# A change to a kernel

A Trainium2 kernel in raw Bass. Each change is traced through the code before it is run; then its result is given, and at the end why.

## The inputs

From the reference program:

~~~python
D_MODEL = 1024
BATCH = 1
SEQ = 1024
DEPTH = 2
SSM_HEADS = 16
SSM_HEAD_DIM = 64
SSM_INNER = SSM_HEADS * SSM_HEAD_DIM
SSM_GROUPS = 2
SSM_STATE = 128
SSM_CONV = 5
SSM_CHUNK = 128
SSM_XBC = SSM_INNER + 2 * SSM_GROUPS * SSM_STATE
POOL_WIDTH = D_MODEL
POOL_WINDOWS = (2, 4, 8, 16)
POOL_GROUP = POOL_WIDTH // len(POOL_WINDOWS)
EVEN_IN = SSM_INNER + SSM_XBC + 2 * SSM_HEADS + POOL_WIDTH
EVEN_MIX = SSM_INNER + POOL_WIDTH
ATT_HEADS = 8
ATT_HEAD_DIM = 64
ATT_BLOCK = 128
REL_BUCKETS = 32
REL_MAX_DIST = 128
FF = 2816
FF_CONV = 3
EPS = 1e-6
N_EVEN = (DEPTH + 1) // 2
N_ODD = DEPTH // 2
kernel_name = 'hybrid_ssd_pool_diffattn_encoder'
~~~

The reference program's inputs, by name, type and shape:

~~~text
x: float32 [1, 1024, 1024]
c: float32 [1, 1024]
norm_g: float32 [2, 4, 1024]
w_ada: float32 [2, 1024, 6144]
b_ada: float32 [2, 6144]
e_w_in: float32 [1, 1024, 3616]
e_conv_w: float32 [1, 5, 1536]
e_conv_b: float32 [1, 1536]
e_dt_bias: float32 [1, 2, 16]
e_a_log: float32 [1, 2, 16]
e_d_skip: float32 [1, 16]
e_ssm_norm: float32 [1, 1024]
e_pool_w: float32 [1, 4, 256, 256]
e_pool_scale: float32 [1, 1024]
e_w_out: float32 [1, 2048, 1024]
o_w_qkv: float32 [1, 1024, 3072]
o_lam_q1: float32 [1, 64]
o_lam_k1: float32 [1, 64]
o_lam_q2: float32 [1, 64]
o_lam_k2: float32 [1, 64]
o_subln: float32 [1, 128]
o_w_o: float32 [1, 1024, 1024]
rel_table: float32 [32, 8]
f_w_up: float32 [2, 1024, 5632]
f_conv_w: float32 [2, 3, 2816]
f_conv_b: float32 [2, 2816]
f_w_down: float32 [2, 2816, 1024]
~~~

## The kernel

This version passes the check below. Parts that the changes do not touch are left out, as marked.

~~~python
from contextlib import ExitStack
import numpy as np
import concourse.bass as bass
from concourse import mybir
P = 128
SEQ = 1024
D = 1024
KT = D // P
CH = SEQ // P
HALF = 512
SSM_HEADS, SSM_HEAD_DIM, SSM_GROUPS, SSM_STATE = 16, 64, 2, 128
HPG = SSM_HEADS // SSM_GROUPS
# ... lines 13 to 25 left out
P_BADA, P_C, P_SSMN, P_PSC, P_SUBLN = 0, 96, 104, 112, 120
P_NG, P_CW = 0, 64
P_FCW, P_FCB, P_CB = 0, 66, 110
U_DT, U_U, U_XS, U_Z = 0, 1, 9, 21
U_OUTB, U_OUTA = 29, 37
U_FFN0, U_ATT, U_WO, U_FFN1 = 45, 111, 135, 143
U_END = 209
ADA_START, ADA_XS, ADA_Z, ADA_END = 8, 24, 34, 48
ADA_PE, ADA_POOL, ADA_DVE = (0, 1, 4), (2, 6), (3, 5, 7)
ADA_IN_XS = (1, 1, 1, 1, 1, 0, 1, 1, 1, 1, 1, 0)
def build(nc, io, out):
    ctx = ExitStack()
    with ctx:
        base = (nc.sbuf_base + 31) // 32 * 32
        KB = 1024
        def at(name, kb, shape, dt=F32):
            return nc.alloc_sbuf_tensor_at(name, shape, dt, offset=base + int(kb * KB))
        def sem(name):
            return ctx.enter_context(nc.semaphore(name))
# ... lines 45 to 51 left out
        AR = 120
# ... lines 53 to 61 left out
        xbc = at("xbc_T", AR, [P, 12, SEQ])
        ada_w = at("ada_w", AR + 48, [P, 2, 8, 256])
        ada_w0 = at("ada_w_first", 32, [P, ADA_START // 2, 8, 512])
        CPW = 1028
        cp = at("conv_in", AR + 64, [P, 2, CPW])
# ... lines 67 to 75 left out
        MS = AR + 82
        ident = at("ident", MS, [P, P])
        ones = at("ones", MS + 0.5, [P, P])
# ... lines 79 to 87 left out
        ada_r = [at("ada_part0", AR + 80.25, [P, 256]), at("ada_part1", MS + 4.25, [P, 256])]
        nlam = at("neg_lam", MS + 3.9375, [P, 8])
        NR = ADA_END - ADA_START
# ... lines 91 to 95 left out
        pG = ctx.enter_context(nc.psum_tensor("psum_gemm", [P, 2, 1024], F32))
        pM = ctx.enter_context(nc.psum_tensor("psum_misc", [P, 2, 1024], F32))
        def scratch(name, shape):
            return nc.dram_tensor(name, shape, F32, kind="Internal").ap()
        z_dram = scratch("z_scratch", [KT, P, SEQ])
# ... lines 101 to 108 left out
        s_xsp = sem("x_moved")
        X_OUT, X_BACK = 32, 48
        s_loaded = [sem("w_loaded0"), sem("w_loaded1")]
        s_hi, s_lo, s_used = sem("w_hi_done"), sem("w_lo_done"), sem("w_used")
# ... lines 113 to 122 left out
        s_adaL, s_mods = [sem("ada_loaded0"), sem("ada_loaded1")], sem("mods_done")
        s_adaP, s_adaV, s_apc, s_avc = (sem("ada_batch_pool"), sem("ada_batch_dve"), sem("ada_step_pool"),
                                        sem("ada_step_dve"))
        s_red = sem("ada_part_summed")
# ... lines 127 to 136 left out
        s_evin = [sem("inproj_evacuated0"), sem("inproj_evacuated1")]
        s_win, s_edge, s_pg = sem("window_sums"), sem("edges_done"), sem("pool_g_done")
        s_ypm, s_ype = sem("yp_product"), sem("yp_evacuated")
        s_yps = [sem("yp_saved0"), sem("yp_saved1")]
        s_dts = sem("dt_saved")
        s_cch, s_conv, s_silu = sem("conv_step"), sem("conv_done"), sem("silu_done")
        s_zs = [sem("z_saved0"), sem("z_saved1")]
# ... lines 144 to 177 left out
        def barrier(eng, who):
            phases[who] = phases.get(who, 0) + 1
            eng.drain().then_inc(s_phase, 1)
            eng.wait_ge(s_phase, 4 * phases[who])
# ... lines 182 to 274 left out
        def residual(who, eng, e, g, a=None, u=None):
# ... lines 276 to 312 left out
        def norm(who, eng, e, src, a, b, between=None, after_first=None):
# ... lines 314 to 457 left out
        def sp_program(sp):
# ... lines 459 to 496 left out
            for u in range(0, U_OUTB):
# ... lines 498 to 503 left out
                if U_XS <= u + 1 < U_Z and not ADA_IN_XS[u + 1 - U_XS]:
                    q = (u + 1 - U_XS) // 6 * 4
                    sp.dma_start(x_dram[q:q + 4].rearrange("k p s -> p k s"), X[:, q:q + 4]).then_inc(s_xsp, 16)
            stream_rest(sp)
        def stream_rest(sp):
# ... lines 509 to 516 left out
            for v in range(3 * ATT_HEADS):
                if v == 2:
                    load_first(sp, 4, U_ATT, [unit_src(wq, 0, 8, c * P, P) for c in (8, 0)])
                if v == 4:
                    sp.wait_ge(s_resV, res_v(4, KT - 1))
                    sp.dma_start(x_dram.rearrange("k p s -> p k s"), X[:]).then_inc(s_xsp, 16)
                h, j = v // 3, v % 3
                load_unit(sp, U_ATT + v, 0, unit_src(wq, 0, 8, (h + 8 * (1, 0, 2)[j]) * P, P))
            for j in range(8):
                if j == 4:
                    sp.wait_ge(s_xsp, X_BACK + 16)
                    sp.wait_ge(s_ol, 2 * KT)
                    sp.dma_start(X[:], x_dram.rearrange("k p s -> p k s")).then_inc(s_xsp, 16)
# ... lines 530 to 556 left out
        def setup_pool(pool):
            pool.memset(ident[:], 0.0).then_inc(s_ident, 1)
            pool.memset(ones[:], 1.0).then_inc(s_ident, 1)
# ... lines 560 to 564 left out
            pool.memset(pick[:, NR - 1:NR], 1.0).then_inc(s_ident, 1)
# ... lines 566 to 574 left out
        def setup_pe(pe):
# ... lines 576 to 581 left out
            pe.matmul(pG[:, 0, 0:2], ones[0:64, :], lamv[0:64, 4:6], start=True, stop=True).then_inc(s_f, 1)
# ... lines 583 to 602 left out
        def setup_act(act):
            act.wait_ge(s_parC, 4)
            act.activation(cs_c[:], par[:, 0, P_C:P_C + 8], ACT.Silu).then_inc(s_cs, 1)
            act.wait_ge(s_f, 1)
            act.activation(nlam[:, 1:3], pG[:, 0, 0:2], ACT.Exp).then_inc(s_lexp, 1)
# ... lines 608 to 633 left out
        def ada_direct_pe(pe, b):
# ... lines 635 to 639 left out
            last.then_inc(s_red, 1)
# ... lines 641 to 649 left out
        def first_mods_dve(dve):
# ... lines 651 to 654 left out
            dve.wait_ge(s_red, ADA_START)
            dve.wait_ge(s_parC, 4)
            dve.tensor_tensor(mods[:, 0:16], pM[:, 1, 512:528], par[:, 0, 0:16], ALU.add).then_inc(s_mods, 1)
            dve.wait_ge(s_mods, 1)
            scale_coef(dve, 0, 0)
            dve.wait_ge(s_small, 1)
        def scale_coef(dve, layer, half):
            m = mods[:, layer * 48 + half * 24 + 8:layer * 48 + half * 24 + 16]
            g = par[:, 1, P_NG + layer * 32 + half * 16:P_NG + layer * 32 + half * 16 + 8]
            dve.scalar_tensor_tensor(coef[:, layer * 4 + half * 2], m, 1.0, g, ALU.add, ALU.mult).then_inc(s_small, 1)
# ... lines 665 to 668 left out
        def ev_in_wait(pe, q, i=0):
            if q >= 2:
                pe.wait_ge(s_evin[q % 2], q // 2 + i)
        def inproj_pe(pe):
            def unit(u, hook=None):
                pe.wait_ge(s_lo, u + 1)
                ev_in_wait(pe, u)
                gemm_tile(pe, u, pG[:, u % 2], rh=Hh, rl=Hl, k_wait=hook).then_inc(s_used, 1)
            def pool_product(n):
                pe.wait_ge(s_pg, 2 * (n + 1))
                g = 3 - n
                for m in range(2):
                    for n in range(2):
                        q = 4 * (3 - g) + 2 * m + n
                        if q >= 3:
                            pe.wait_ge(s_ype, q - 2)
# ... lines 685 to 689 left out
            def hook_of(u):
                def hook(k):
                    if k == 4:
                        for b in ada_of(u - 2)[0 if U_XS <= u - 2 < U_Z else 1:]:
                            ada_pe(pe, b)
                    if k == 5 and u == U_XS:
                        pool_product(3)
# ... lines 697 to 702 stand in the diff
            for u in range(1, U_XS):
                unit(u, hook=hook_of(u))
                if u == 3:
                    pe.wait_ge(s_pconst, 32)
                if u >= 3 and u % 2 == 1:
                    pool_product((u - 3) // 2)
            for u in range(U_XS, U_OUTB):
                unit(u, hook=hook_of(u))
            for b in ada_of(U_OUTB - 2)[1:]:
                ada_pe(pe, b)
        def inproj_act(act):
            act.wait_ge(s_used, 1)
            act.activation(dt_row[96:128, :], pG[96:128, 0, :], ACT.Copy).then_inc(s_evin[0], 1)
            split_hi(act, 2)
            def yp_evac(q):
# ... lines 718 to 722 left out
                act.activation(t[:, m, n * HALF:(n + 1) * HALF],
                               pM[:, (q % 3) // 2, (q % 3) % 2 * HALF:(q % 3) % 2 * HALF + HALF], ACT.Copy,
                               scale=par[:, 0, P_PSC + 2 * g + m:P_PSC + 2 * g + m + 1]).then_inc(s_ype, 1)
            act.wait_ge(s_init, 4)
            for j in range(8):
                u = U_U + j
                act.wait_ge(s_used, u + 1)
# ... lines 730 to 732 left out
                act.activation(up[:, j % 2, 8:8 + SEQ], pG[:, u % 2], ACT.Copy).then_inc(s_evin[u % 2], 1)
# ... lines 734 to 738 left out
            def silu(j):
# ... lines 740 to 742 left out
                act.activation(xbc[:, j], ca[:, j % 2], ACT.Silu).then_inc(s_silu, 1)
            for j in range(12):
                u, s = U_XS + j, j % 2
                act.wait_ge(s_used, u + 1)
                split_hi(act, u + 2)
                act.activation(cp[:, s, 2:2 + SEQ], pG[:, u % 2], ACT.Copy).then_inc(s_evin[u % 2], 1)
                act.wait_ge(s_evin[u % 2], u // 2 + 1)
                if j >= 2:
                    act.wait_ge(s_silu, j - 1)
                else:
                    act.wait_ge(s_yps[s], 48)
                act.activation(ca[:, s], cp[:, s, 0:SEQ], ACT.Identity, bias=par[:, 2, P_CB + j:P_CB + j + 1],
                               scale=par[:, 1, P_CW + j:P_CW + j + 1]).then_inc(s_tap, 1)
                if j:
                    silu(j - 1)
# ... lines 758 to 770 stand in the diff
                dve.memset(up[:, s, 8 + SEQ:UPW], 0.0).then_inc(s_init, 1)
                dve.memset(cp[:, s, 0:2], 0.0).then_inc(s_init, 1)
                dve.memset(cp[:, s, 2 + SEQ:CPW], 0.0).then_inc(s_init, 1)
            dve.wait_ge(s_init, 8)
# ... lines 775 to 778 left out
            for j in range(8):
# ... lines 780 to 793 left out
                dve.scalar_tensor_tensor(pg[:, s], w[:, s, 8:8 + SEQ], 1.0 / POOL_WINDOWS[g],
                                         up[:, s, 8:8 + SEQ], ALU.mult, ALU.subtract).then_inc(s_pg, 1)
                for b in ada_of(u)[1 if j >= 4 else 2:]:
                    ada_dve(dve, b)
            for j in range(12):
# ... lines 799 to 801 left out
                for k in range(1, 5):
                    if k > 1:
                        dve.wait_ge(s_cch, 3 * j + k - 1)
                    dve.scalar_tensor_tensor(ca[:, s], cp[:, s, k:k + SEQ], par[:, 1, P_CW + k * 12 + j:P_CW + k * 12 + j + 1],
                                             ca[:, s], ALU.mult, ALU.add).then_inc(s_cch if k < 4 else s_conv, 1)
# ... lines 807 to 817 stand in the diff
            pool.dma_start(dt_dram, dt_row[96:128, :]).then_inc(s_dts, 16)
            adds = 0
            for j in range(8):
                u, s, g = U_U + j, j % 2, 3 - j // 2
                pool.wait_ge(s_evin[u % 2], u // 2 + 1)
                if j >= 2:
                    pool.wait_ge(s_pg, j - 1)
                for lv, (src, dst, off, lo, hi) in enumerate(((up, ta, None, 1, 1040), (ta, tb, 1, 2, 1039),
# ... lines 826 to 830 left out
                    pool.tensor_tensor(dst[:, s, lo:hi], src[:, s, l:l + n], src[:, s, r:r + n], ALU.add
                                       ).then_inc(s_win, 1)
                    adds += 1
                if u >= 3 and u % 2 == 1:
                    yp_save(pool, (u - 3) // 2)
            yp_save(pool, 3)
# ... lines 837 to 843 stand in the diff
            pool.wait_ge(s_dts, 48)
        def yp_save(pool, n):
            for m in range(2):
                pool.wait_ge(s_ype, 4 * n + 2 * m + 2)
# ... lines 848 to 850 left out
        def load_tiles(pool, dst, dram, n=KT):
            for part, (k0, k1) in enumerate(((0, LOAD_A), (LOAD_A, n))):
                pool.dma_start(dst[:, k0:k1], dram[k0:k1].rearrange("k p s -> p k s")).then_inc(s_ypl[part], 16)
# ... lines 854 to 856 left out
        def mods_pe(pe):
            pe.wait_ge(s_mods, 2)
            for m in range(2):
                mm = pe.transpose(pM[:, 1, m * NR:(m + 1) * NR], ada_r[1][0:NR, m * P:(m + 1) * P], ident[0:NR, 0:NR])
            mm.then_inc(s_red, 1)
        def mods_dve(dve):
            dve.wait_ge(s_red, ADA_END + 1)
            for m in range(2):
                dve.tensor_tensor(mods[:, 16:96].rearrange("p (r m) -> p r m", m=2)[:, :, m], pM[:, 1, m * NR:(m + 1) * NR],
                                  par[:, 0, 16:96].rearrange("p (r m) -> p r m", m=2)[:, :, m], ALU.add).then_inc(s_mods, 1)
            dve.wait_ge(s_mods, 4)
            for l in range(2):
                for h in range(2):
                    if (l, h) != (0, 0):
                        scale_coef(dve, l, h)
                    gate_coef(dve, l, h)
            def shift(n):
                o = SHIFTS[n][0] * 48 + SHIFTS[n][1] * 8
                return mods[:, o:o + 8]
            for n in range(len(SHIFTS)):
                dve.tensor_copy(bhl[:, n, :, 0], shift(n)).then_inc(s_small, 1)
            dve.wait_ge(s_small, 8 + len(SHIFTS))
            for n in range(len(SHIFTS)):
                dve.tensor_tensor(bhl[:, n, :, 1], shift(n), bhl[:, n, :, 0].bitcast(F32), ALU.subtract).then_inc(s_small, 1)
        xS = at("x_S", 0, [P, CH, 1024])
        yS = at("y_S", AR, [P, CH, 1024])
        BS = at("B_S", AR + 48, [P, CH, 256])
        Gm = at("G_scores", AR + 56, [P, 2, SEQ])
        tri = at("tri", AR + 64, [P, 2, P])
# ... lines 886 to 888 left out
        T2 = at("cs_rows", AR + 68, [64, SEQ], F32R)
        csb = at("exp_bias", AR + 72, [P, CH, 32])
        dtT = at("dt_T", AR + 73, [32, SEQ])
        sel = at("sel", AR + 77, [64, 32])
        selR = at("sel_r", AR + 77.25, [64, 32], F32R)
        dskip = at("d_skip", AR + 77.5, [P, 16])
        dtb = at("dt_bias", AR + 77.625, [P, 32])
# ... lines 896 to 910 stand in the diff
        tmp = at("off_tmp", AR + 56, [P, 2, 1024])
        st = at("state", AR + 68, [P, 2, 1024])
        yp_in = at("yp_in", 64, [P, KT, SEQ])
        zT = at("z_T", 0, [P, KT, SEQ])
        acc_o = at("acc_out", AR + 64, [P, SEQ])
        s_sdl, s_sc = sem("ssd_loaded"), sem("ssd_consts")
        s_xst, s_xsc = [sem("xs_T0"), sem("xs_T1")], [sem("xs_copied0"), sem("xs_copied1")]
        s_bt, s_bc = sem("B_transposed"), sem("B_copied")
        s_sp, s_spe, s_cs2, s_csc = (sem("softplus_steps"), sem("softplus_exp"),
                                                  sem("cumsum_done"), sem("cumsum_copied"))
        s_ex, s_T2h, s_T2l = (sem("decays_exp"), sem("cs_rows_hi"),
# ... lines 922 to 925 left out
        s_xw, s_Sp, s_st, s_off, s_tmp, s_yacc = ([sem("xw0"), sem("xw1")], [sem("S0"), sem("S1")],
                                                  [sem("st0"), sem("st1")], [sem("off0"), sem("off1")],
                                                  [sem("offtmp0"), sem("offtmp1")], sem("y_accumulated"))
        s_std2 = [sem("st_decayed0"), sem("st_decayed1")]
# ... lines 930 to 941 stand in the diff
            pool.wait_ge(s_sc, 3)
            for d in range(2):
                pool.affine_select(out=tri[:, d], in_=tri[:, d], compare_op=ALU.is_ge, fill=0.0, base=-d,
                                   pattern=[[1, P]], channel_multiplier=-1).then_inc(s_sc, 1)
            for d, sg in ((0, 1), (1, -1)):
                pool.affine_select(out=mask[:, d], in_=mask[:, d], compare_op=ALU.is_ge, fill=MASKED, base=0,
                                   pattern=[[sg, P]], channel_multiplier=-sg).then_inc(s_sc, 1)
            n = 7
            for half in range(2):
                for d in range(2):
                    pool.wait_ge(s_sc, n)
                    pool.affine_select(out=sel[:, 16 * d:16 * d + 16], in_=sel[:, 16 * d:16 * d + 16],
                                       compare_op=ALU.not_equal, fill=1.0 - 2.0 * d, base=-16 * d - 32 * half,
                                       pattern=[[-1, 16]], channel_multiplier=1).then_inc(s_sc, 1)
                    n += 1
            pool.wait_ge(s_sc, n)
            pool.tensor_copy(maskR[:], mask[:]).then_inc(s_sc, 1)
# ... lines 959 to 1035 stand in the diff
            then(dve.tensor_tensor(z, e, z2, ALU.mult))
            then(dve.tensor_tensor(z2, z, z, ALU.mult))
            then(dve.tensor_scalar(p, z2, 1.0 / 15, None, ALU.mult))
            for k in (13, 11, 9, 7, 5, 3):
                then(dve.scalar_tensor_tensor(p, p, 1.0 / k, z2, ALU.add, ALU.mult))
            then(dve.scalar_tensor_tensor(p, p, 1.0, z, ALU.add, ALU.mult))
            then(dve.tensor_scalar(r, v, 0.0, None, ALU.max))
            then(dve.scalar_tensor_tensor(dtS[:].rearrange("p c h -> p (c h)"), p, 2.0, r, ALU.mult, ALU.add))
# ... lines 1044 to 1091 stand in the diff
                    for n in range(2):
# ... lines 1093 to 1105 stand in the diff
                    act.wait_ge(s_dif[d], h + 1)
                    for c in range(CH):
                        last = act.activation(E_[:, h % 2, d, c * P:(c + 1) * P], pG[:, d, c * P:(c + 1) * P], ACT.Exp,
# ... lines 1109 to 1114 stand in the diff
            pool.dma_start(skew_dram, skew).then_inc(s_fs, 16)
        def diag_dve(dve):
            def evac(h):
                dve.wait_ge(s_y, h + 1)
# ... lines 1119 to 1130 stand in the diff
            for h in range(SSM_HEADS - 4, SSM_HEADS):
                evac(h)
        def heads_of(t, c, d):
            return t[:, c, 16 * d:16 * d + 16].rearrange("p (h o) -> p h o", o=1).to_broadcast([P, 16, 64])
# ... lines 1135 to 1138 left out
        def off_pe(pe):
            def outb_half(j, part):
                u = U_OUTB + j
                if part == 0:
# ... lines 1143 to 1146 left out
                mm = gemm_tile(pe, u, outb_ps(j), rh=Hh, rl=Hl, ks=range(4 * part, 4 * part + 4), k_wait=kw)
                if part == 1:
                    mm.then_inc(s_used, 1)
# ... lines 1150 to 1173 left out
        def off_act(act):
            for k in range(KT):
                if k in (0, LOAD_A):
                    act.wait_ge(s_ypl[k > 0], 16)
                act.activation(Hh[:, k], yp_in[:, k], ACT.Copy).then_inc(s_oh, 1)
            for j in range(8):
                act.wait_ge(s_used, U_OUTB + j + 1)
# ... lines 1181 to 1183 left out
                act.activation(acc_o[:], outb_ps(j), ACT.Copy).then_inc(s_evb, 1)
        def off_pool(pool):
            n = [0]
            def acc(t, d):
# ... lines 1188 to 1191 left out
                pool.tensor_tensor(yS[:, c], yS[:, c], tmp[:, d], ALU.add).then_inc(s_yacc, 1)
# ... lines 1193 to 1215 left out
        def off_dve(dve):
            def yp_lo(k):
                dve.wait_ge(s_oh, k + 1)
                dve.tensor_tensor(Hl[:, k], yp_in[:, k], Hh[:, k].bitcast(F32), ALU.subtract).then_inc(s_ol, 1)
            for t in range(CH):
                for d in range(2):
# ... lines 1222 to 1233 left out
                    if 1 <= t < CH - 1:
# ... lines 1235 to 1239 left out
                        dve.tensor_tensor(st[:, d], st[:, d], pG[:, 0], ALU.add).then_inc(s_st[d], 1)
# ... lines 1241 to 1250 left out
        def outa_pe(pe):
# ... lines 1252 to 1262 left out
            def unit(j, ks):
                mm = gemm_tile(pe, U_OUTA + j, outa_ps(j), rh=Hh, rl=Hl, ks=ks)
                if ks[-1] == KT - 1:
                    mm.then_inc(s_used, 1)
# ... lines 1267 to 1291 left out
        def outa_act(act):
            act.wait_ge(s_used, U_OUTA)
            for k in range(KT):
                act.wait_ge(s_yz, k + 1)
                act.activation(Hh[:, k], O[:, k], ACT.Copy, scale=ssm_norm(k)).then_inc(s_nh, 1)
# ... lines 1297 to 1300 left out
            act.dma_start(X[:], x_dram.rearrange("k p s -> p k s")).then_inc(s_xsp, 16)
            split_hi(act, U_OUTA + 3)
            act.wait_ge(s_R, 2)
            act.activation(row_f[:], pM[:, 1], ACT.Copy).then_inc(s_rowc, 1)
            def ready(j):
                act.wait_ge(s_used, U_OUTA + j + 1)
# ... lines 1307 to 1310 left out
        def outa_dve(dve):
# ... lines 1312 to 1322 left out
            def square(k):
# ... lines 1324 to 1326 left out
                dve.tensor_tensor(sq_sum[:], sq_sum[:], zT[:, k], ALU.add).then_inc(s_addV, 1)
# ... lines 1328 to 1339 left out
            for j in range(8):
                dve.wait_ge(s_used, U_OUTA + j + 1)
# ... lines 1342 to 1345 left out
                dve.tensor_tensor(O[:, j], O[:, j], acc_in[:, j], ALU.add).then_inc(s_eva, 1)
# ... lines 1347 to 1723 left out
        def att_act(act):
# ... lines 1725 to 1762 left out
            def o_std(h):
                act.wait_ge(s_osq, CH * (h + 1))
                act.activation(o_sd[:, h % 2], o_ss[:, h % 2], ACT.Sqrt, bias=eps[:, 0:1], scale=1.0 / P).then_inc(s_osd, 1)
            def v_hi(h):
                act.wait_ge(s_vT, h + 1)
                if h == 0:
                    act.wait_ge(s_xsp, X_BACK + 16)
                act.activation(v_hl[:, h % 2, :, 0], pG[:, 1].rearrange("p (c e) -> p c e", c=CH), ACT.Copy
                               ).then_inc(s_vh, 1)
            def o_copy(h):
                act.wait_ge(s_oT, h + 1)
                act.activation(v_t[:], pG[:, 1], ACT.Copy, scale=nlam[:, 4:5]).then_inc(s_oe, 1)
# ... lines 1775 to 1811 left out
        def o_hi(act, k):
            act.wait_ge(s_ord[k == 6], 16)
            act.activation(Hh[:, k], o_raw[:, k], ACT.Copy).then_inc(s_oh, 1)
        def att_dve(dve):
            def kq_lo(h, j, n):
# ... lines 1817 to 1819 left out
                dve.scalar_tensor_tensor(qk[h % 2][i + 1][:, c], bank(h, j, n), (1.0, -ATT_DH ** -0.5)[j],
                                         qk[h % 2][i][:, c].bitcast(F32), ALU.mult, ALU.subtract).then_inc(s_kql, 1)
# ... lines 1822 to 1846 left out
            def a_lo(g):
                dve.wait_ge(s_aTh, g + 1)
                dve.tensor_tensor(aT[:, g % 2, 1], pG[:, 1].rearrange("p (c q) -> p c q", c=CH),
                                  aT[:, g % 2, 0].bitcast(F32), ALU.subtract).then_inc(s_aTl, 1)
            def o_sum(g):
# ... lines 1852 to 1855 left out
                dve.scalar_tensor_tensor(o_t[:, h % 2, b], pG[:, 0, 256 * i:256 * i + P], inv[:, g % 8, 0:1], o_p[:, i],
                                         ALU.mult, ALU.add).then_inc(s_on, 1)
# ... lines 1858 to 1860 left out
            def v_lo(h):
                dve.wait_ge(s_vh, h + 1)
                dve.tensor_tensor(v_hl[:, h % 2, :, 1], pG[:, 1].rearrange("p (c e) -> p c e", c=CH),
                                  v_hl[:, h % 2, :, 0].bitcast(F32), ALU.subtract).then_inc(s_vl, 1)
            for j in range(2):
                dve.wait_ge(s_kqh, 2 * j + 2)
                i = (2, 0)[j]
                dve.scalar_tensor_tensor(qk[0][i + 1][:], t_kq[j][:], c_in[:, j:j + 1], qk[0][i][:].bitcast(F32), ALU.add,
                                         ALU.subtract).then_inc(s_kql, 2)
# ... lines 1870 to 1896 left out
        def o_lo(dve, k):
            dve.wait_ge(s_oh, KT + k + 1)
            dve.tensor_tensor(Hl[:, k], o_raw[:, k], Hh[:, k].bitcast(F32), ALU.subtract).then_inc(s_ol, 1)
        def att_pool(pool):
# ... lines 1901 to 1905 left out
            pool.wait_ge(s_used, U_ATT)
            load_strip(0)
            load_strip(1)
            for h in range(ATT_HEADS):
# ... lines 1910 to 1919 left out
                if h == 5:
                    pool.wait_ge(s_used, U_WO)
# ... lines 1922 to 1927 left out
        def wo_pe(pe):
# ... lines 1929 to 1942 left out
            unit(0, range(LAST, KT)).then_inc(s_used, 1)
            for j in range(1, 8):
                unit(j, range(KT)).then_inc(s_used, 1)
        def wo_act(act):
            act.wait_ge(s_oT, ATT_HEADS)
            act.activation(Hh[:, LAST], pG[:, 1], ACT.Copy, scale=nlam[:, 4:5]).then_inc(s_oh, 1)
            def ready(j):
                act.wait_ge(s_used, U_WO + j + 1)
# ... lines 1951 to 1953 left out
        def wo_dve(dve):
# ... lines 1955 to 1957 left out
            for j in range(8):
                dve.wait_ge(s_used, U_WO + j + 1)
# ... lines 1960 to 1965 left out
        def out_pe(pe):
            for j in range(KT):
# ... lines 1968 to 1970 left out
                for c in range(CH):
                    last = pe.transpose(pG[:, j % 2, c * P:(c + 1) * P], X[:, j, c * P:(c + 1) * P], ident[:])
                last.then_inc(s_xT, 1)
        def out_act(act):
            for j in range(KT):
                act.wait_ge(s_xT, KT + j + 1)
                act.activation(ost[:, :, j * P:(j + 1) * P], pG[:, j % 2].rearrange("p (c q) -> p c q", c=CH), ACT.Copy
# ... lines 1978 to 1984 left out
        def program(who, e):
            def do(fs):
                if fs.get(who):
                    fs[who](e)
            do(dict(pool=setup_pool, pe=setup_pe, act=setup_act, dve=setup_dve))
# ... lines 1990 to 1999 stand in the diff
            do(dict(pool=outa_pool, pe=outa_pe, act=outa_act, dve=outa_dve))
            if who == "dve":
                ffn_pads_dve(e, 0)
                e.wait_ge(s_xsp, X_BACK)
            residual(who, e, 2, lambda k: coef[:, 1, k:k + 1], a_of(2), U_FFN0)
            do(dict(pe=lambda e: ffn_first_pe(e, 0, U_FFN0)))
            do(dict(act=lambda e: ffn_early_act(e, 0, U_FFN0), dve=lambda e: ffn_first_dve(e, 0, U_FFN0)))
            norm(who, e, 3, X, a_of(2), mod_of(0, 3),
                 after_first=dict(act=lambda e: ffn_first_act(e, 0, U_FFN0)).get(who))
            do(dict(pe=lambda e: ffn_pe(e, 0, U_FFN0), act=lambda e: ffn_act(e, 0, U_FFN0),
                    dve=lambda e: ffn_dve(e, 0, U_FFN0)))
            residual(who, e, 4, lambda k: coef[:, 3, k:k + 1], a_of(4), U_ATT)
            do(dict(pe=att_first_pe))
            do(dict(act=att_early_act, dve=att_early_dve))
            norm(who, e, 5, X, a_of(4), mod_of(1, 0), after_first=dict(act=att_first_act, dve=att_first_dve).get(who))
            do(dict(pool=att_pool, pe=att_pe, act=att_act, dve=att_dve))
            do(dict(pe=wo_pe, act=wo_act, dve=wo_dve))
            if who == "dve":
                e.wait_ge(s_xsp, X_BACK + 32)
# ... lines 2019 to 2075 left out
~~~

## The check

Each version is built for the chip and then run in the instruction-level simulator with its race detector on. The run must end, and the outputs must be finite and agree with the reference within bounds. A version can fail by a data race, a semaphore race, a deadlock, NaN or inf, wrong values, a read of memory that it has not written, or a refusal by the build. The simulator fills memory that was never written with NaN and refuses most reads of bytes that still belong to an earlier tile. The race detector takes semaphore waits and drains, with what follows from them, as order. Queue order serves between TensorE's matmuls and transposes, except in the row-tile case below; on another engine it does not order a compute instruction's write after an earlier compute instruction's read, whatever the distance. It also counts as data races, when nothing orders them, two engines on one PSUM bank and 32-partition quadrant, reads included; two matmuls from different row tiles of one tiling mode into one bank and quadrant; and two Pool instructions in which different Q7 cores both read or both write the same 16 partitions, the cores being counted from each operand's start partition. A wait on an engine's compute instruction covers its earlier compute instructions. Most reads of SBUF or PSUM bytes last written under another tensor's name are refused, padding included.

## Change 1, to the kernel above

~~~diff
--- before.py
+++ after.py
@@ -697,6 +697,12 @@
                     if k == 7 and not U_XS <= u - 1 < U_Z:
                         for b in ada_of(u - 1)[:1]:
                             ada_pe(pe, b)
+                    if U_Z <= u < U_Z + 4 and k in (2, 6):
+                        xs_turn(pe, 2 * (u - U_Z) + k // 6)
+                    if u == U_Z + 4 and k == 2:
+                        dt_turn(pe)
+                    if u == U_Z + 6 and k == 5:
+                        cumsum_pe(pe)
                 return hook
             pe.wait_ge(s_fc, 4)
             unit(0, hook=normed(pe, 0))
@@ -758,13 +764,20 @@
             for j in range(8):
                 u = U_Z + j
                 s = j % 2
+                if j < 4:
+                    xs_copy(act, 2 * j)
+                    xs_copy(act, 2 * j + 1)
+                if j == 4:
+                    softplus_act(act)
+                if j == 7:
+                    decays_act(act)
                 act.wait_ge(s_used, u + 1)
                 split_hi(act, u + 2)
                 if j == 0:
                     silu(11)
                 if j >= 2:
                     act.wait_ge(s_zs[s], 16 * (j // 2))
-                act.activation(cp[:, s, 0:SEQ], pG[:, u % 2], ACT.Silu).then_inc(s_evin[u % 2], 1)
+                act.activation(z_tile(j), pG[:, u % 2], ACT.Silu).then_inc(s_evin[u % 2], 1)
         def inproj_dve(dve):
             for s in range(2):
                 dve.memset(up[:, s, 0:8], 0.0).then_inc(s_init, 1)
@@ -807,11 +820,15 @@
                 for b in ada_of(u):
                     ada_dve(dve, b)
             for j in range(8):
+                if j == 7:
+                    bias_dve(dve)
                 split_lo(dve, U_Z + j + 2)
                 for b in ada_of(U_Z + j):
                     ada_dve(dve, b)
-            dve.wait_ge(s_red, ADA_END)
-            dve.tensor_copy(ada_r[1][0:NR, :], pM[0:NR, 1, 512:768]).then_inc(s_mods, 1)
+                if j in (3, 4):
+                    softplus_dve(dve, j - 3)
+                if j == 5:
+                    cumsum_dve(dve)
         def inproj_pool(pool):
             pool.wait_ge(s_init, 8)
             pool.wait_ge(s_evin[0], 1)
@@ -837,7 +854,11 @@
             for j in range(8):
                 u = U_Z + j
                 pool.wait_ge(s_evin[u % 2], u // 2 + 1)
-                pool.dma_start(z_dram[j], cp[:, j % 2, 0:SEQ]).then_inc(s_zs[j % 2], 16)
+                pool.dma_start(z_dram[j], z_tile(j)).then_inc(s_zs[j % 2], 16)
+                if j == 1:
+                    ssd_loads(pool)
+                if j == 3:
+                    ssd_consts(pool)
             for s in range(2):
                 pool.wait_ge(s_zs[s], 64)
                 pool.wait_ge(s_yps[s], 48)
@@ -896,15 +917,16 @@
         alog = at("a_log", AR + 77.75, [P, 32])
         dtS = at("dt_S", AR + 78, [P, CH, 32])
         offE = at("off_decay", AR + 79, [P, CH, 32])
-        wS = at("state_weight", AR + 80, [P, CH, 32])
-        dec = at("chunk_decay", AR + 81, [P, CH, 32])
-        sp_ = at("softplus", 64, [P, 8, 256])
-        aS = at("a_S", 72, [P, CH, 32])
-        csS = at("cs_S", 73, [P, CH, 32])
-        totS = at("tot_S", 74, [P, CH, 32])
-        arg = at("exp_args", 75, [P, 2, CH, 32])
-        w0 = at("w0", 77, [P, CH, 32])
-        lnd = at("ln_dt", 78, [P, CH, 32])
+        wS = at("state_weight", AR + 74, [P, CH, 32])
+        dec = at("chunk_decay", AR + 73, [P, CH, 32])
+        sp_ = at("softplus", AR, [P, 8, 256])
+        aS = at("a_S", AR + 8, [P, CH, 32])
+        csS = at("cs_S", AR + 9, [P, CH, 32])
+        totS = at("tot_S", AR + 10, [P, CH, 32])
+        arg = at("exp_args", AR + 11, [P, 2, CH, 32])
+        z_out = at("z_out", AR + 24, [P, 2, SEQ])
+        w0 = at("w0", AR + 13, [P, CH, 32])
+        lnd = at("ln_dt", AR + 14, [P, CH, 32])
         E_ = at("decays", 32, [P, 2, 2, SEQ])
         W_ = at("chunk_weights", 48, [P, 4, SEQ])
         xw = at("x_w", AR + 32, [P, 2, 1024])
@@ -930,12 +952,19 @@
         s_yt, s_yz = sem("y_transposed"), sem("y_gated")
         s_rowc = sem("row_factor_copied")
         s_eva = sem("output_evacuated")
+        s_gm = sem("scores_copied")
         NC_CONST = 14
-        def ssd1_pool(pool):
+        def z_tile(j):
+            return cp[:, j % 2, 0:SEQ] if j < 4 else z_out[:, j % 2]
+        def ssd_loads(pool):
+            pool.wait_ge(s_silu, 12)
             pool.dma_start(dtT[:], dt_dram).then_inc(s_sdl, 16)
             pool.dma_start(dskip[:], io["e_d_skip"].to_broadcast([P, 16])).then_inc(s_sdl, 16)
             pool.dma_start(dtb[:], io["e_dt_bias"].rearrange("a b c -> a (b c)").to_broadcast([P, 32])).then_inc(s_sdl, 16)
             pool.dma_start(alog[:], io["e_a_log"].rearrange("a b c -> a (b c)").to_broadcast([P, 32])).then_inc(s_sdl, 16)
+        def ssd_consts(pool):
+            for x in range(2):
+                pool.wait_ge(s_zs[x], 32)
             pool.memset(tri[:], 1.0).then_inc(s_sc, 1)
             pool.memset(mask[:], 0.0).then_inc(s_sc, 1)
             pool.memset(sel[:], 0.0).then_inc(s_sc, 1)
@@ -959,77 +988,80 @@
             pool.tensor_copy(identR[:], ident[:]).then_inc(s_sc, 1)
             pool.tensor_copy(selR[:], sel[:]).then_inc(s_sc, 1)
             assert n + 3 == NC_CONST
-            pool.wait_ge(s_sdl, 64)
-        def ssd1_pe(pe):
+        def xs_turn(pe, c):
+            if c == 0:
+                pe.wait_ge(s_ype, 16)
+                pe.wait_ge(s_silu, 8)
+            else:
+                pe.wait_ge(s_xsc[(c - 1) % 2], (c - 1) // 2 + 1)
+            for j in range(KT):
+                last = pe.transpose(pM[:, 0, j * P:(j + 1) * P], xbc[:, j, c * P:(c + 1) * P], ident[:])
+            last.then_inc(s_xst[c % 2], 1)
+        def dt_turn(pe):
+            pe.wait_ge(s_sdl, 64)
             for c in range(CH):
-                s = c % 2
-                if c >= 2:
-                    pe.wait_ge(s_xsc[s], c // 2)
-                for j in range(KT):
-                    last = pe.transpose(pG[:, s, j * P:(j + 1) * P], xbc[:, j, c * P:(c + 1) * P], ident[:])
-                last.then_inc(s_xst[s], 1)
-                if c == 3:
-                    pe.wait_ge(s_sdl, 64)
-                    for cc in range(CH):
-                        last = pe.transpose(pM[:, 0, cc * 32:(cc + 1) * 32], dtT[:, cc * P:(cc + 1) * P],
-                                            ident[0:32, 0:32])
-                    last.then_inc(s_bt, 1)
-            pe.wait_ge(s_sp, 1)
-            for c in range(CH):
-                for g in range(2):
-                    o = (c % 4) * 256 + g * P
-                    last = pe.transpose(pM[:, c // 4, o:o + P], xbc[:, 8 + g, c * P:(c + 1) * P], ident[:])
+                last = pe.transpose(pM[:, 1, c * 32:(c + 1) * 32], dtT[:, c * P:(c + 1) * P], ident[0:32, 0:32])
             last.then_inc(s_bt, 1)
-            pe.wait_ge(s_xsc[0], 4)
-            pe.wait_ge(s_xsc[1], 4)
+        def cumsum_pe(pe):
+            for x in range(2):
+                pe.wait_ge(s_xsc[x], 4)
             pe.wait_ge(s_sp, 17)
             pe.wait_ge(s_sc, NC_CONST)
             for d in range(2):
-                pe.matmul(pG[:, 0, d * P:(d + 1) * P], tri[:, d], aS[:, :, d * 16:(d + 1) * 16], start=True, stop=True)
-            pe.matmul(pG[:, 0, 512:768], ones[:], aS[:], start=True, stop=True).then_inc(s_cs2, 1)
-            pe.wait_ge(s_bc, 2)
-            for g in range(2):
-                for c in range(CH):
-                    cc = slice(c * P, (c + 1) * P)
-                    last = pe.matmul(pM[:, g, cc], xbc[:, 8 + g, cc], xbc[:, 10 + g, cc], start=True, stop=True)
-                last.then_inc(s_bt, 1)
-            pe.wait_ge(s_csc, 2)
+                pe.matmul(pM[:, 0, d * P:(d + 1) * P], tri[:, d], aS[:, :, d * 16:(d + 1) * 16], start=True, stop=True)
+            pe.matmul(pM[:, 0, 512:768], ones[:], aS[:], start=True, stop=True).then_inc(s_cs2, 1)
+        def cs_rows_pe(pe):
+            pe.wait_ge(s_csc, 3)
             for c in range(CH):
-                last = pe.transpose(pG[0:32, 1, c * P:(c + 1) * P], csS[:, c], ident[:])
+                last = pe.transpose(pM[0:32, 0, c * P:(c + 1) * P], csS[:, c], ident[:])
             last.then_inc(s_cs2, 1)
-        def ssd1_act(act):
+        def scores_pe(pe, g):
             for c in range(CH):
-                act.wait_ge(s_xst[c % 2], c // 2 + 1)
-                if c == 0:
-                    act.wait_ge(s_xsp, X_OUT)
-                act.activation(xS[:, c], pG[:, c % 2], ACT.Copy).then_inc(s_xsc[c % 2], 1)
-                if c == 4:
-                    act.wait_ge(s_sp, 2)
-                    act.activation(sp_[:, 2], sp_[:, 1], ACT.Exp, scale=-1.0).then_inc(s_spe, 1)
-                    act.activation(alog[:], alog[:], ACT.Exp).then_inc(s_spe, 1)
+                cc = slice(c * P, (c + 1) * P)
+                last = pe.matmul(pM[:, 1 - g, cc], xbc[:, 8 + g, cc], xbc[:, 10 + g, cc], start=True, stop=True)
+            last.then_inc(s_bt, 1)
+        def b_turn(pe, h):
+            pe.wait_ge(s_gm, h + 1)
+            for c in range(4 * h, 4 * h + 4):
+                for g in range(2):
+                    o = (c % 4) * 256 + g * P
+                    last = pe.transpose(pM[:, 1 - h, o:o + P], xbc[:, 8 + g, c * P:(c + 1) * P], ident[:])
+            last.then_inc(s_bt, 1)
+        def xs_copy(act, c):
+            act.wait_ge(s_xst[c % 2], c // 2 + 1)
+            if c == 0:
+                act.wait_ge(s_xsp, X_OUT)
+            act.activation(xS[:, c], pM[:, 0], ACT.Copy).then_inc(s_xsc[c % 2], 1)
+        def softplus_act(act):
+            act.wait_ge(s_sp, 2)
+            act.activation(sp_[:, 2], sp_[:, 1], ACT.Exp, scale=-1.0).then_inc(s_spe, 1)
+            act.activation(alog[:], alog[:], ACT.Exp).then_inc(s_spe, 1)
+        def decays_act(act):
             act.wait_ge(s_lndt, 1)
             act.activation(lnd[:], lnd[:], ACT.Ln).then_inc(s_lndt, 1)
             act.wait_ge(s_csc, 7)
             act.activation(offE[:], arg[:, 0], ACT.Exp).then_inc(s_ex, 1)
             act.activation(w0[:], arg[:, 1], ACT.Exp).then_inc(s_ex, 1)
             act.activation(dec[:], totS[:], ACT.Exp).then_inc(s_ex, 1)
-            for g in range(2):
-                act.wait_ge(s_bt, g + 3)
-                act.activation(Gm[:, g], pM[:, g], ACT.Copy)
-            act.wait_ge(s_cs2, 2)
-            act.activation(T2[0:32, :], pG[0:32, 1], ACT.Copy).then_inc(s_T2h, 1)
-        def ssd1_dve(dve):
-            n = [0]
+        def scores_act(act, g):
+            act.wait_ge(s_bt, g + 2)
+            if g == 0:
+                act.wait_ge(s_red, ADA_END)
+            act.activation(Gm[:, g], pM[:, 1 - g], ACT.Copy).then_inc(s_gm, 1)
+        sp_n = [0]
+        def softplus_dve(dve, part):
             def then(ins):
                 ins.then_inc(s_sp, 1)
-                n[0] += 1
-                dve.wait_ge(s_sp, n[0])
+                sp_n[0] += 1
+                dve.wait_ge(s_sp, sp_n[0])
             v, ax, e, d, z, z2, p, r = (sp_[:, k] for k in range(8))
             v3 = v.rearrange("p (c h) -> p c h", c=CH)
-            dve.wait_ge(s_bt, 1)
-            then(dve.tensor_tensor(v3, pM[:, 0, 0:256].rearrange("p (c h) -> p c h", c=CH),
-                                   dtb[:].rearrange("p (o h) -> p o h", o=1).to_broadcast([P, CH, 32]), ALU.add))
-            then(dve.scalar_tensor_tensor(ax, v, -1.0, v, ALU.mult, ALU.max))
+            if part == 0:
+                dve.wait_ge(s_bt, 1)
+                then(dve.tensor_tensor(v3, pM[:, 1, 0:256].rearrange("p (c h) -> p c h", c=CH),
+                                       dtb[:].rearrange("p (o h) -> p o h", o=1).to_broadcast([P, CH, 32]), ALU.add))
+                then(dve.scalar_tensor_tensor(ax, v, -1.0, v, ALU.mult, ALU.max))
+                return
             dve.wait_ge(s_spe, 1)
             then(dve.tensor_scalar(d, e, 2.0, None, ALU.add))
             then(dve.reciprocal(z2, d))
@@ -1044,48 +1076,63 @@
             dve.wait_ge(s_spe, 2)
             na = alog[:].rearrange("p (o h) -> p o h", o=1).to_broadcast([P, CH, 32])
             then(dve.scalar_tensor_tensor(aS[:], dtS[:], -1.0, na, ALU.mult, ALU.mult))
-            assert n[0] == 17, n
+            assert sp_n[0] == 17, sp_n
             dve.tensor_scalar(lnd[:], dtS[:], 1e-37, None, ALU.max).then_inc(s_lndt, 1)
-            dve.wait_ge(s_bt, 2)
-            for h in range(2):
-                dve.tensor_copy(BS[:, 4 * h:4 * h + 4].rearrange("p c n -> p (c n)"), pM[:, h]).then_inc(s_bc, 1)
+        FWD, BWD = slice(0, 16), slice(16, 32)
+        def cumsum_dve(dve):
+            f, b = FWD, BWD
             dve.wait_ge(s_cs2, 1)
-            f, b = slice(0, 16), slice(16, 32)
-            cf = pG[:, 0, 0:128].rearrange("p (c h) -> p c h", c=CH)
-            cb = pG[:, 0, 128:256].rearrange("p (c h) -> p c h", c=CH)
+            cf = pM[:, 0, 0:128].rearrange("p (c h) -> p c h", c=CH)
+            cb = pM[:, 0, 128:256].rearrange("p (c h) -> p c h", c=CH)
             dve.tensor_copy(csS[:, :, f], cf).then_inc(s_csc, 1)
             dve.tensor_copy(csS[:, :, b], cb).then_inc(s_csc, 1)
-            dve.tensor_copy(totS[:].rearrange("p c h -> p (c h)"), pG[:, 0, 512:768]).then_inc(s_csc, 1)
+            dve.tensor_copy(totS[:].rearrange("p c h -> p (c h)"), pM[:, 0, 512:768]).then_inc(s_csc, 1)
             dve.wait_ge(s_csc, 3)
             dve.tensor_copy(arg[:, 0, :, f], csS[:, :, f]).then_inc(s_csc, 1)
             dve.tensor_tensor(arg[:, 0, :, b], totS[:, :, b], csS[:, :, b], ALU.subtract).then_inc(s_csc, 1)
             dve.tensor_tensor(arg[:, 1, :, f], totS[:, :, f], csS[:, :, f], ALU.subtract).then_inc(s_csc, 1)
             dve.tensor_copy(arg[:, 1, :, b], csS[:, :, b]).then_inc(s_csc, 1)
+        def bias_dve(dve):
+            f, b = FWD, BWD
             dve.wait_ge(s_lndt, 2)
+            dve.wait_ge(s_zs[1], 32)
             dve.scalar_tensor_tensor(csb[:, :, f], csS[:, :, f], -1.0, lnd[:, :, f], ALU.mult, ALU.add).then_inc(s_csc, 1)
             dve.tensor_tensor(csb[:, :, b], csS[:, :, b], lnd[:, :, b], ALU.add).then_inc(s_csc, 1)
             dve.wait_ge(s_ex, 3)
             dve.tensor_tensor(wS[:], w0[:], dtS[:], ALU.mult).then_inc(s_csc, 1)
-            dve.wait_ge(s_T2h, 1)
-            dve.tensor_tensor(T2[32:64, :], pG[0:32, 1], T2[0:32, :].bitcast(F32), ALU.subtract).then_inc(s_T2l, 1)
+        def b_copy(dve, h):
+            dve.wait_ge(s_bt, h + 4)
+            dve.tensor_copy(BS[:, 4 * h:4 * h + 4].rearrange("p c n -> p (c n)"), pM[:, 1 - h]).then_inc(s_bc, 1)
         def diag_pe(pe):
             def y_of(h):
                 if h >= 4:
                     pe.wait_ge(s_yev, h - 3)
+                elif h == 0:
+                    pe.wait_ge(s_bc, 2)
+                elif h == 2:
+                    pe.wait_ge(s_mods, 4)
                 pe.wait_ge(s_M, h + 1)
                 ps = pM[:, (h % 4) // 2, (h % 2) * HALF:(h % 2) * HALF + HALF]
                 for c in range(CH):
                     last = pe.matmul(ps[:, c * 64:(c + 1) * 64], W_[:, h % 4, c * P:(c + 1) * P],
                                      xS[:, c, h * 64:(h + 1) * 64], start=True, stop=True)
                 last.then_inc(s_y, 1)
+            cs_rows_pe(pe)
+            for q in (U_OUTB, U_OUTB + 1):
+                ev_in_wait(pe, q)
             for h in range(SSM_HEADS):
                 for d in range(2):
                     hd = 16 * d + h
+                    if h == d == 0:
+                        pe.wait_ge(s_mods, 2)
+                        scores_pe(pe, 0)
                     if h >= 1:
                         pe.wait_ge(s_exp, 2 * h - 1 + d)
                     for n in range(8 if h < 2 else 1):
                         pe.matmul(pG[:, d, n % 2 * HALF:(n % 2 + 1) * HALF], identR[:],
                                   maskR[:, d:d + 1].to_broadcast([P, 4, P]), start=True, stop=True)
+                    if h == d == 0:
+                        pe.wait_ge(s_T2l, 1)
                     for n in range(2):
                         pe.matmul(pG[:, d, n * HALF:(n + 1) * HALF], selR[:, hd:hd + 1].to_broadcast([64, P]),
                                   T2[:, n * HALF:(n + 1) * HALF], start=True, stop=False)
@@ -1093,13 +1140,25 @@
                         o = pG[:, d, n * HALF:(n + 1) * HALF]
                         last = pe.matmul(o, identR[:], maskR[:, d:d + 1].to_broadcast([P, 4, P]), start=False, stop=True)
                     last.then_inc(s_dif[d], 1)
+                if h == 0:
+                    scores_pe(pe, 1)
+                elif h < 3:
+                    b_turn(pe, h - 1)
+                elif h == 3:
+                    pe.wait_ge(s_bc, 1)
+                    mods_pe(pe)
                 if h >= 3:
                     y_of(h - 3)
             y_of(SSM_HEADS - 3)
             y_of(SSM_HEADS - 2)
             y_of(SSM_HEADS - 1)
         def diag_act(act):
+            act.wait_ge(s_cs2, 2)
+            act.activation(T2[0:32, :], pM[0:32, 0], ACT.Copy).then_inc(s_T2h, 1)
+            scores_act(act, 0)
             for h in range(SSM_HEADS):
+                if h == 1:
+                    scores_act(act, 1)
                 for d in range(2):
                     if h >= 2:
                         act.wait_ge((s_sum, s_M)[d], h - 1)
@@ -1109,6 +1168,7 @@
                                               bias=csb[:, c, 16 * d + h:16 * d + h + 1])
                     last.then_inc(s_exp, 1)
         def diag_pool(pool):
+            pool.wait_ge(s_used, U_OUTB)
             load_tiles(pool, yp_in, yp_dram)
             pool.wait_ge(s_fs, 16)
             skew = bass.AP(tensor=f_dram.tensor, offset=P - 1, ap=[[2048, ATT_HEADS], [-1, P], [1, STRIP]])
@@ -1119,12 +1179,22 @@
                 ps = pM[:, (h % 4) // 2, (h % 2) * HALF:(h % 2) * HALF + HALF].rearrange("p (c q) -> p c q", c=CH)
                 dve.scalar_tensor_tensor(yS[:, :, h * 64:(h + 1) * 64], xS[:, :, h * 64:(h + 1) * 64],
                                          dskip[:, h:h + 1], ps, ALU.mult, ALU.add).then_inc(s_yev, 1)
+            dve.wait_ge(s_T2h, 1)
+            dve.tensor_tensor(T2[32:64, :], pM[0:32, 0], T2[0:32, :].bitcast(F32), ALU.subtract).then_inc(s_T2l, 1)
+            dve.wait_ge(s_red, ADA_END)
+            dve.tensor_copy(ada_r[1][0:NR, :], pM[0:NR, 1, 512:768]).then_inc(s_mods, 1)
             for h in range(SSM_HEADS):
+                if h in (1, 2):
+                    b_copy(dve, h - 1)
+                if h == 3:
+                    mods_dve(dve)
                 dve.wait_ge(s_exp, 2 * h + 2)
                 dve.tensor_tensor(E_[:, h % 2, 1], E_[:, h % 2, 1], E_[:, h % 2, 0], ALU.add).then_inc(s_sum, 1)
                 if h >= 4:
                     evac(h - 4)
                 dve.wait_ge(s_sum, h + 1)
+                if h < 2:
+                    dve.wait_ge(s_gm, h + 1)
                 if h >= 4:
                     dve.wait_ge(s_y, h - 3)
                 dve.tensor_tensor(W_[:, h % 4], E_[:, h % 2, 1], Gm[:, h // HPG], ALU.mult).then_inc(s_M, 1)
@@ -1990,10 +2060,6 @@
             norm(who, e, 0, X, a_of(0), mod_of(0, 0),
                  dict(pool=None, pe=ada_first_pe, act=first_split_act, dve=first_mods_dve)[who])
             do(dict(pool=inproj_pool, pe=inproj_pe, act=inproj_act, dve=inproj_dve))
-            barrier(e, who)
-            do(dict(pe=mods_pe, dve=mods_dve))
-            do(dict(pool=ssd1_pool, pe=ssd1_pe, act=ssd1_act, dve=ssd1_dve))
-            barrier(e, who)
             do(dict(pool=diag_pool, pe=diag_pe, act=diag_act, dve=diag_dve))
             barrier(e, who)
             do(dict(pool=off_pool, pe=off_pe, act=off_act, dve=off_dve))
~~~

### Trace

1. The diff, in order.
 - `inproj_pe` hooks gain `xs_turn` (turns 0 to 7 in units U_Z to U_Z+3), `dt_turn` and `cumsum_pe`, all on `pM`.
 - `inproj_act` gains `xs_copy`, `softplus_act` and `decays_act`; z tiles 4 to 7 go to `z_out`.
 - `inproj_dve` gains softplus, cumsum and bias parts; the ada copy moves to `diag_dve`.
 - `inproj_pool` gains `ssd_loads` (after j=1) and `ssd_consts` (after j=3).
 - Addresses: `wS` moves AR+80 to AR+74, `dec` AR+81 to AR+73; the softplus tiles move to AR..AR+15; `z_out` is AR+24..32.
 - `diag_*` takes the row, score and B turns, and the mods work. Two barriers go.

2. `xs_turn`. In unit 21, k=2 gives c=0 and k=6 gives c=1; unit 24 gives 6 and 7. Turn 0 waits `s_ype` 16 and `s_silu` 8, so `pM` is evacuated and xbc 0..7 exist. Turn c waits for the copy of c-1. ACT copies c=0 and c=1 before waiting `s_used` 22. Does that lock? Unit 21 needs `s_lo` 22 and the evacuation of unit 19, both from earlier trips. It does not lock.

3. Writes over `xbc`. `z_out` covers xbc 6 and 7 and is first written at j=4, after ACT passed `s_xst[1]` 4 for c=7. `sp_`, `aS`, `arg`, `w0` and `lnd` cover xbc 0..3; DVE begins after `s_bt` 1, behind every xs transpose on PE. xbc 8..11 remain whole, and `s_sdl` 64 carries `s_silu` 12 to PE. These overlays hold.

4. `cp` (AR+64, 8224 bytes) against constants and `csb`. `ssd_consts` waits both `s_zs` at 32, so z0..z3 are out. `csb` at AR+72 meets the last bytes of `cp[1]`, and `bias_dve` waits `s_zs[1]` 32. T2 at AR+68 comes after ACT's own wait for 48. No clash.

5. Chain of waits for softplus. DVE j=3 waits `s_bt` 1 from unit U_Z+4, whose `s_lo` came at j=2. ACT j=4 waits `s_sp` 2 and then exponentiates. DVE j=4 runs to 17. `cumsum_pe` in U_Z+6 waits 17; DVE j=5 waits `s_cs2` 1; ACT j=7 waits `s_csc` 7; DVE j=7 waits `s_lndt` 2 and `s_ex` 3. No cycle appears.

6. Diag counts. `s_bt`: dt 1, scores 2 and 3, B turns 4 and 5. `scores_act(g)` waits g+2 and `b_copy(h)` waits h+4. Banks: scores 0 in `pM[:,1]` after `s_mods` 2; scores 1 in `pM[:,0]` after `s_T2l` 1; B turn 0 after `s_gm` 1, B turn 1 after `s_gm` 2. `mods_pe` waits `s_bc` 1; y(0) waits `s_bc` 2; y(2) waits `s_mods` 4. At h=2 DVE waits `s_bt` 5, which PE reaches with `s_exp` 4 from ACT h=1, needing no later DVE work. `ev_in_wait(29)` asks 14 of 14 odd units and `ev_in_wait(30)` asks 15 of 15 even ones. All reachable, and the banks are handed over in order.

7. Removed barrier and the in-proj activations. `load_tiles` of `yp_in` waits `s_used` U_OUTB, so the units have read their operands, and its DRAM source is covered by the ending waits `s_yps` 48 and `s_dts` 48. `Gm` over `ada_w` waits `s_red` ADA_END. Those hold.

8. Now `dt_dram`. Writer: `pool.dma_start(dt_dram, dt_row[96:128, :]).then_inc(s_dts, 16)`. Reader: `pool.dma_start(dtT[:], dt_dram)` in `ssd_loads`. Formerly `pool.wait_ge(s_dts, 48)` stood before the reader. Now the reader follows j=1 of the z loop, while that wait remains after the loop. The only new wait is `s_silu` 12. Does another order them? Both DMAs are issued from Pool, but the Trainium skill's DMA page says two DMAs through one engine or queue are not ordered and only the full completion increment gives order. `s_evin`, `s_pg`, `s_ype` and `s_zs` do not come from this DMA. No printed line before the reader waits on `s_dts`. Some of `inproj_act` and `yp_save` is left out, so a wait there cannot be excluded. On the printed lines this is a DRAM read after write that nothing orders, although much time lies between.

9. `dec` and `wS` after diag. `dec` takes AR+73..74, `wS` AR+74..75. `st = at("state", AR + 68, [P, 2, 1024])` is 8192 bytes, AR+68..AR+76, and `st[:,1]` is AR+72..76. The old places AR+80..82 lay outside it; the new ones lie inside `st[:,1]`. Are they alive then? They are the chunk decay and the state weight, per chunk, with `s_std2` (state decayed) and `xw` belonging to the off phase. The exact reads are left out, but `off_dve` updates `st` for 1 <= t < CH-1, and those chunks need decays and weights.

10. How step 9 shows. After the first write of `st[:,1]`, a read of `dec` meets bytes written under the name `state`. If weights for the next chunk in direction 0 are read under direction 0's own semaphores, nothing orders them with the write of `st[:,1]`, which is a race. Either way the phase cannot give right results.

11. Weighing. The reused banks, overlays and counts close. Two faults stand: the unguarded `dt_dram` read, met during in-proj, and the overlay of `dec` and `wS` by `st`, met in the off phase. The first comes far earlier and is a data race; the second may be reported as a race or as a read of another tensor's bytes. The forecast is a failure, most likely by a data race, with the refused read second.

Verdict before the run: it fails with a data race (chance of passing: 4 in 100).

### Result

The version failed with a data race.

~~~text
RaceCondition: Single-core race (core 0)
WRITE(y_S_97) without proper synchronization with prior op READ(z_out_121) that updates z_saved0 to 64, but this WRITE only waited on z_saved0 >= 48. The prior op is SDMA packets on SWDGE queue 0 (qPoolDynamic) engines 0,1,2,3,4,5,6,7,8,9,10,11,12,13,14,15 (#20 on engine 0).
Prior Instruction I-20072 :  PL DMACopy wait:S[inproj_evacuated1]>=14 out=[dt.float32@z_scratch_set+786432:[[1024, 128], [1, 1024]]] in=[dt.float32@z_out_121_set:[[2048, 128], [1, 1024]]] queue=qPoolDynamic mode=Copy oob_is_err=True cce_op=AluOpType.bypass single_packet=False ant_dge_precooked=False  update:S[z_saved0]+=16
Current Instruction I-16965 : DVE TensorScalarPtr wait:S[y_done]>=1 out=[dt.float32@y_S_97_set:[[8192, 128], [1024, 8], [1, 64]]] in=[dt.float32@x_S_96_set:[[8192, 128], [1024, 8], [1, 64]], dt.float32@d_skip_109_set:[[16, 128], [1, 1]], dt.float32@psum_misc_set:[[2048, 128], [1, 512]]] op0=AluOpType.mult reverse0=False op1=AluOpType.add reverse1=False apply_transpose=False is_tensor_scalar_addr=False is_scalar_tensor_tensor=True is_tensor_tensor_scan=False negate_second_output=False  update:S[y_evacuated]++1
~~~

## Trying a fix

The message names Pool's save of z tile 6: its read of `z_out` takes `z_saved0` to 64, while DVE's write of `y_S` is ordered only after 48. `yS` covers AR..AR+32 and the new `z_out` AR+24..AR+32. Only Pool waits `s_zs` at 64; the removed barriers used to pass such waits to DVE. `evac(0)` must supply both counts, since tile 7 in the other half has the same slip. The `dt_dram` read of step 8 drew no report, so a left-out wait likely orders it. Step 9 still stands: `st` covers AR+68..AR+76. `dec` fits at AR+76, the dead tail of `dtT`. `wS` can return to AR+80 only once `ada_part0` at AR+80.25 is finished, so its product goes behind DVE's wait for `s_red` ADA_END.

~~~diff
--- before.py
+++ after.py
@@ -918,6 +918,6 @@
         dtS = at("dt_S", AR + 78, [P, CH, 32])
         offE = at("off_decay", AR + 79, [P, CH, 32])
-        wS = at("state_weight", AR + 74, [P, CH, 32])
-        dec = at("chunk_decay", AR + 73, [P, CH, 32])
+        wS = at("state_weight", AR + 80, [P, CH, 32])
+        dec = at("chunk_decay", AR + 76, [P, CH, 32])
         sp_ = at("softplus", AR, [P, 8, 256])
         aS = at("a_S", AR + 8, [P, CH, 32])
@@ -1099,6 +1099,4 @@
             dve.scalar_tensor_tensor(csb[:, :, f], csS[:, :, f], -1.0, lnd[:, :, f], ALU.mult, ALU.add).then_inc(s_csc, 1)
             dve.tensor_tensor(csb[:, :, b], csS[:, :, b], lnd[:, :, b], ALU.add).then_inc(s_csc, 1)
-            dve.wait_ge(s_ex, 3)
-            dve.tensor_tensor(wS[:], w0[:], dtS[:], ALU.mult).then_inc(s_csc, 1)
         def b_copy(dve, h):
             dve.wait_ge(s_bt, h + 4)
@@ -1176,4 +1174,7 @@
         def diag_dve(dve):
             def evac(h):
+                if h == 0:
+                    for x in range(2):
+                        dve.wait_ge(s_zs[x], 64)
                 dve.wait_ge(s_y, h + 1)
                 ps = pM[:, (h % 4) // 2, (h % 2) * HALF:(h % 2) * HALF + HALF].rearrange("p (c q) -> p c q", c=CH)
@@ -1184,4 +1185,6 @@
             dve.wait_ge(s_red, ADA_END)
             dve.tensor_copy(ada_r[1][0:NR, :], pM[0:NR, 1, 512:768]).then_inc(s_mods, 1)
+            dve.wait_ge(s_ex, 3)
+            dve.tensor_tensor(wS[:], w0[:], dtS[:], ALU.mult).then_inc(s_csc, 1)
             for h in range(SSM_HEADS):
                 if h in (1, 2):
~~~

Each `s_zs` receives four increments of 16, issued by Pool without help from `diag_dve`, so the new waits end and order both halves of `z_out` before `yS`. `dec` and `wS` then lie outside `st`. `w0` and `dtS` stay whole until the moved product, and its `s_ex` wait also keeps `totS` safe from `evac`. The remaining risk is a left-out tensor at AR+76, or another hand-over that the removed barriers used to cover. Chance of passing: 74 in 100.

The patched version passed the check.

The run confirms that the patched version passes, though it was not run on a chip. The two waits for 64 cure the reported fault for both halves of `z_out`, with no order beyond what the overlay needs. Moving `wS` and `dec` was not tested alone, so that hunk is not proven; that AR+80.25 is free after ADA_END rests on left-out lines. The patch gives up doing the `wS` product during the in-projection. The waits could also stand before the head loop.

## Why change 1 failed

The deciding rule is on the Trainium skill's DMA page: only the full completion increment shows that a DMA has finished. The highest `s_zs[0]` value behind DVE's write came from ACT's `16 * (j // 2)` at j=6. Before the change every z tile sat in `cp` at AR+64, outside `y_S`.

For `st` over `dec` and `wS` the rule is that a value must keep its bytes until its last read. At AR+81 and AR+80 they lay outside `st`.

On a chip the write could alter z before it is saved. The long gap makes that unlikely, but nothing excludes it; not run.

The trace in hindsight. The forecast reached the outcome by a wrong cause: it rested on `dt_dram`, and the `y_S` over `z_out` pair was missed. Step 3, "These overlays hold", is true of the writes over `xbc` that it lists, but it did not ask which tensor is later written over `z_out`. Step 7 looked at the removed barriers but left out the `s_zs` 64 waits they carried. Step 11, "The reused banks, overlays and counts close", is false for the same pair. Its "Two faults stand" is false for `dt_dram`: the patched version leaves those printed lines alone and passed, so likely a left-out wait orders the read. Step 8 rested on those left-out lines. Steps 9 and 10 rest partly on left-out reads, but the overlap of addresses is real. The patched version moves both tensors out. That fault was not run alone.

To carry over. When a barrier is removed or a DMA source gets a new address, list every later tensor over those bytes. Check that its writer itself inherits the DMA's full semaphore count, not only the engine that issued the DMA.
